# A change to a kernel

A Trainium2 kernel in raw Bass. Each change is traced through the code before it is run; then its result is given, and at the end why.

## The inputs

From the reference program:

~~~python
D_MODEL = 1024
BATCH = 1
SEQ = 512
DEPTH = 1
HEAD_DIM = 64
D_MIX = D_MODEL
NSA_HEADS = 8
NSA_KV_HEADS = 2
NSA_Q_PER_KV = NSA_HEADS // NSA_KV_HEADS
DIL_HEADS = 8
W_NSA = NSA_HEADS * HEAD_DIM
W_KV = NSA_KV_HEADS * HEAD_DIM
W_DIL = DIL_HEADS * HEAD_DIM
CMP_LEN = 32
CMP_STRIDE = 16
CMP_HIDDEN = 256
SEL_BLOCK = 64
SEL_TOP_N = 16
SWA_WINDOW = 512
DIL_PATTERNS = ((128, 1), (512, 4), (2048, 16))
BLOCK = 128
ROPE_THETA = 500000.0
ROPE_DIMS = HEAD_DIM // 4
RMS_EPS = 1e-6
NEG_INF = -1e30
FORCE_SCORE = 1e4
IN_SPLITS = (W_NSA,
             W_KV, W_KV,
             W_KV, W_KV,
             W_KV, W_KV,
             3 * NSA_HEADS,
             W_NSA,
             W_DIL, W_DIL, W_DIL,
             W_DIL)
D_IN = sum(IN_SPLITS)
kernel_name = "hymba_nsa_dilated_hybrid"
_drawn_inputs = setup_inputs
def setup_inputs(seed: int = 0) -> dict:
    key = jax.random.key(seed)
    ks = jax.random.split(key, 14)
    f32 = jnp.float32
    x = jax.random.normal(ks[0], (BATCH, SEQ, D_MODEL), f32)
    offs = jax.random.randint(ks[1], (BATCH, 1), 0, 4096, dtype=jnp.int32)
    positions = offs + jnp.arange(SEQ, dtype=jnp.int32)[None, :]
    pre_norm_g = 1.0 + 0.02 * jax.random.normal(ks[2], (DEPTH, D_MODEL), f32)
    w_in = jax.random.normal(ks[3], (DEPTH, D_MODEL, D_IN), f32) * D_MODEL ** -0.5
    cmp_k_pos = 0.1 * jax.random.normal(ks[4], (DEPTH, CMP_LEN, HEAD_DIM), f32)
    cmp_k_w1 = jax.random.normal(ks[5], (DEPTH, CMP_LEN * HEAD_DIM, CMP_HIDDEN), f32) * (CMP_LEN * HEAD_DIM) ** -0.5
    cmp_k_w2 = jax.random.normal(ks[6], (DEPTH, CMP_HIDDEN, HEAD_DIM), f32) * CMP_HIDDEN ** -0.5
    cmp_v_pos = 0.1 * jax.random.normal(ks[7], (DEPTH, CMP_LEN, HEAD_DIM), f32)
    cmp_v_w1 = jax.random.normal(ks[8], (DEPTH, CMP_LEN * HEAD_DIM, CMP_HIDDEN), f32) * (CMP_LEN * HEAD_DIM) ** -0.5
    cmp_v_w2 = jax.random.normal(ks[9], (DEPTH, CMP_HIDDEN, HEAD_DIM), f32) * CMP_HIDDEN ** -0.5
    w_out = jax.random.normal(ks[10], (DEPTH, D_MIX, D_MODEL), f32) * D_MIX ** -0.5
    post_norm_g = 1.0 + 0.02 * jax.random.normal(ks[11], (DEPTH, D_MODEL), f32)
    return {"x": x, "positions": positions, "pre_norm_g": pre_norm_g, "w_in": w_in,
            "cmp_k_pos": cmp_k_pos, "cmp_k_w1": cmp_k_w1, "cmp_k_w2": cmp_k_w2,
            "cmp_v_pos": cmp_v_pos, "cmp_v_w1": cmp_v_w1, "cmp_v_w2": cmp_v_w2,
            "w_out": w_out, "post_norm_g": post_norm_g}
def setup_inputs(seed=0):
    import zlib
    import numpy as np
    out = dict(_drawn_inputs(seed))
    spreads = {}
    factors = {'cmp_k_pos': 6.361, 'post_norm_g': 4.002}
    for name, (base, spread) in spreads.items():
        noise = np.random.default_rng([zlib.crc32(name.encode()), seed]).standard_normal(out[name].shape)
        drawn = base * np.exp(spread * noise) if base else spread * noise
        out[name] = __import__('jax').numpy.asarray(drawn.astype(out[name].dtype))
    for name, factor in factors.items():
        out[name] = (out[name] * factor).astype(out[name].dtype)
    return out
~~~

## The kernel

This version passes the check below. Parts that the changes do not touch are left out, as marked.

~~~python
from contextlib import ExitStack
import numpy as np
import concourse.bass as bass
from concourse import mybir
ALU = mybir.AluOpType
ACT = mybir.ActivationFunctionType
AX = mybir.AxisListType.X
F32 = mybir.dt.float32
F32R = mybir.dt.float32r
F16 = mybir.dt.float16
BF16 = mybir.dt.bfloat16
I32 = mybir.dt.int32
P = 128
S = 512
DM = 1024
HD = 64
NT = S // P
NC = DM // P
NSA_PAIRS = 4
DIL_PAIRS = 4
PAIRS = NSA_PAIRS + DIL_PAIRS
CL, CS, CH = 32, 16, 256
NB = (S - CL) // CS + 1
CP = 32
EPS = 1e-6
SCALE = HD ** -0.5
NEG = -1e30
BIG = 3e38
COL = dict(q_a=0, k_cmp=512, v_cmp=640, k_slc=768, v_slc=896, k_win=1024, v_win=1152, gate=1280,
           z_a=1304, q_b=1816, k_b=2328, v_b=2840, z_b=3352)
NG = 24
VSG = 2 * P + NG
C_ID, C_INV = 0, P
NF = HD // 4
C_CAUSAL = C_INV + NF
C_DIL = C_CAUSAL + S
C_CADD = C_DIL + S
C_CVAL = C_CADD + NT * CP
C_END = C_CVAL + NT * CP
TWO_PI = 2 * np.pi
TP1 = 6.28125
TP2 = float(np.round((TWO_PI - TP1) * 2 ** 20) / 2 ** 20)
TP3 = float(np.float32(TWO_PI - TP1 - TP2))
ROUND = 1.5 * 2 ** 23
PI_IN = 3.1415925
ROPE, COPY, SILU = "rope", "copy", "silu"
# ... lines 47 to 61 left out
def hymba_kernel(nc, x, positions, pre_g, w_in, ck_pos, ck_w1, ck_w2, cv_pos, cv_w1, cv_w2, w_out, post_g,
                 consts, out):
    tiles = weight_tiles()
    NW = len(tiles)
    NPH = NW - 12
    NZ = 4
    ZP = 8
    proj = [r for r in range(NW) if tiles[r][0] in ("proj", "pair")]
    t_of = {r: t for t, r in enumerate(proj)}
    NPRE = len(proj) - NZ
    ropes = [r for r in proj if tiles[r][2] == ROPE]
    rho_of = {r: n for n, r in enumerate(ropes)}
    R_VSG, R_VB, R_W1K, R_W1V = (tiles.index((kind, 0, None)) for kind in ("vsg", "vb", "w1k", "w1v"))
    R_QB = tiles.index(("proj", COL["q_b"], ROPE))
    R_KB = tiles.index(("proj", COL["k_b"], ROPE))
    G = 4 * (2 * NSA_PAIRS + DIL_PAIRS)
    ctx = ExitStack()
    with ctx:
        def sb(name, shape, dt=F32):
            return ctx.enter_context(nc.sbuf_tensor(name, shape, dt))
        def sem(name):
            return ctx.enter_context(nc.semaphore(name))
        def r32(ap):
            return ap.bitcast(F32R)
        cst = sb("cst", [P, C_END])
        ident = cst[:, C_ID:C_ID + P]
        inv = cst[:, C_INV:C_INV + NF]
# ... lines 89 to 103 left out
        stat = sb("stat", [P, 64])
# ... lines 105 to 110 left out
        def overlay(*specs):
            with ExitStack() as own:
                return [own.enter_context(nc.sbuf_tensor(n, [P, w], F32))[:, :] for n, w in specs]
# ... lines 114 to 120 left out
        FW = 16 * 2 * NB
        fkh, fkl, fvh, fvl, _, f_tmp, kc_t, vc_t, xf, xs, vt, rr, cos_t, sin_t = overlay(
            ("fkh", FW), ("fkl", FW), ("fvh", FW), ("fvl", FW), ("gap", 4 * (1024 - FW)), ("f_tmp", 1024),
            ("kc_t", S), ("vc_t", S), ("xf", 2 * S), ("xs", 2 * S), ("vt", S), ("rr", 2 * S),
            ("cos_t", S), ("sin_t", S))
# ... lines 126 to 132 left out
        PW = 1280
# ... lines 134 to 142 left out
        posf = startup[0:NT, P:2 * P]
        ang = startup[:, 256:256 + NT * NF].rearrange("p (t f) -> p t f", t=NT)
        trn = startup[:, 512:512 + 2 * NT * NF].rearrange("p (i t f) -> p i t f", i=2, t=NT)
        red = startup[:, 768:768 + 2 * NT * NF].rearrange("p (i t f) -> p i t f", i=2, t=NT)
        tok = startup[:, 1024:1024 + 2 * S].rearrange("p (i t a d) -> p i t a d", i=2, t=NT, a=2)
        xjunk = startup[:, 5632:5632 + DM]
        zf = zreg[:, :, :].rearrange("p a s -> p (a s)")
# ... lines 150 to 153 left out
        post = [zf[:, 640 + 32 * i:672 + 32 * i] for i in range(2)]
        h1s = [zf[0:2 * NB, 704 + 256 * i:960 + 256 * i] for i in range(2)]
        h1kt = zf[:, 1216:1216 + 4 * NB].rearrange("p (j n) -> p j n", j=2)
        h1vt = zf[:, 1344:1472].rearrange("p (j g n) -> p j g n", j=2, g=2)
        kbd_h = sb("kbd_h", [P, 2 * CP])
        kbd_l = sb("kbd_l", [P, 2 * CP])
        vbd = zf[0:2 * CP, 1856:1856 + P]
        ps = ctx.enter_context(nc.psum_tensor("ps", [P, 8, S], F32))
        x_load = [sem(f"x_load{t}") for t in range(NT)]
        c_load = sem("c_load")
        t_load = sem("t_load")
        p_load = sem("p_load")
        g_load = sem("g_load")
        k_load = sem("k_load")
        w_load = [sem(f"w_load{s}") for s in range(4)]
        w_hi, w_lo, w_used = sem("w_hi"), sem("w_lo"), sem("w_used")
        ssq, var, std, rstd, xn_done = sem("ssq"), sem("var"), sem("std"), sem("rstd"), sem("xn_done")
        pos_f, pos_t, angle, table_tok, table_tr, table = (sem("pos_f"), sem("pos_t"), sem("angle"), sem("table_tok"),
                                                         sem("table_tr"), sem("table"))
        tok_set = sem("tok_set")
        x_tr, h_hi, h_lo = sem("x_tr"), sem("h_hi"), sem("h_lo")
        t_evac, swapped, xs_zero = sem("t_evac"), [sem(f"swapped{s}") for s in range(2)], sem("xs_zero")
        rope_mul, rope_u, rope_add, rope_hi, rope_lo = (sem("rope_mul"), sem("rope_u"), sem("rope_add"),
                                                        sem("rope_hi"), sem("rope_lo"))
        zeroed = sem("zeroed")
        pos_tr, pos_cp = sem("pos_tr"), sem("pos_cp")
        f_built, f_hid, f_lod = sem("f_built"), sem("f_hid"), sem("f_lod")
        h1_silu, h1_tr, h1_cp, c_mm, c_hi, c_lo = (sem("h1_silu"), sem("h1_tr"), sem("h1_cp"), sem("c_mm"),
                                                   sem("c_hi"), sem("c_lo"))
        v_hi, v_rest, v_mid, v_done = sem("v_hi"), sem("v_rest"), sem("v_mid"), sem("v_done")
# ... lines 184 to 202 left out
        def off(qt):
            return P * qt * (qt + 1) // 2
        def width(r):
            return 2 * VSG if tiles[r][0] == "vsg" else DM
        def unit(U):
            if U < 2 * NSA_PAIRS:
                return U // 2, U % 2, 2 * (U % 2)
            i = U - 2 * NSA_PAIRS
            return NSA_PAIRS + i, 2 + i, 4 + 2 * i
        def qk_slot(n):
            if n < 3:
                return k_h[:, n - 1, :], k_l[:, n - 1, :]
            if n < 11:
                return q_h[:, n - 3, :], q_l[:, n - 3, :]
            return k_h[:, n - 9, :], k_l[:, n - 9, :]
        def mixed_after(U):
            if U < 2 * NSA_PAIRS:
                return U // 2 if U % 2 else None
            return U - NSA_PAIRS
        NU = 2 * NSA_PAIRS + DIL_PAIRS
        UZ = ZP * (NZ - 1) // 4
        def o_bank(U):
            return 6 if U < UZ else 6 + U % 2
        block = ctx.enter_context(nc.Block())
        @block.sync
        def _(sp):
# ... lines 229 to 262 left out
            def swap_halves(n):
                sp.wait_ge(t_evac, t_of[ropes[n]] + 1)
                if n == 0:
                    sp.wait_ge(xs_zero, 1)
                if n >= 2:
                    sp.wait_ge(rope_add, n - 1)
                half = HD // 8
                for base in (0, HD):
                    for a, b in ((base, base + half), (base + half, base)):
                        sp.dma_start(xs[a:a + half, n % 2, :], xf[b:b + half, n % 2, :]).then_inc(swapped[n % 2], 16)
            for r in range(NW):
# ... lines 274 to 277 left out
                load_weights(r)
            sp.wait_ge(w_used, NPH + NZ)
            sp.dma_start(gpost, post_g.partition_broadcast(P)).then_inc(g_load, 16)
            sp.wait_ge(pv_done, 4 * NU)
# ... lines 282 to 290 left out
        def _(pool):
            nc.gpsimd.memset(tok[:, 0], 0.0)
            nc.gpsimd.memset(tok[:, 1], 1.0).then_inc(tok_set, 1)
            for i, pos in enumerate((ck_pos, cv_pos)):
                for h in range(2):
# ... lines 296 to 305 left out
            nc.gpsimd.memset(xs[:, :, :], 0.0).then_inc(xs_zero, 1)
            pool.wait_ge(table, 2)
            for n, r in enumerate(ropes):
                pool.wait_ge(t_evac, t_of[r] + 1)
                if n >= 3:
                    pool.wait_ge(rope_lo, n - 2)
                dst = rr[:, n % 2, :] if n else kc_t
                nc.gpsimd.tensor_tensor(dst, xf[:, n % 2, :], cos_t, ALU.mult).then_inc(rope_u, 1)
            def mixed(o):
                mx = mix[:, o % 2, :]
                if o < NSA_PAIRS:
                    pool.wait_ge(o_read, 2 * o + 2)
                    nc.gpsimd.tensor_tensor(mx, mx, zreg[:, o, :], ALU.mult).then_inc(mix_z, 1)
                pool.wait_ge(m_hi, o + 1)
                nc.gpsimd.tensor_tensor(r32(q_l[:, o, :]), mx, q_h[:, o, :], ALU.subtract).then_inc(m_lo, 1)
            for U in range(NU):
                for i in range(2):
                    qt = 3 - i
                    N = P * (qt + 1)
                    pool.wait_ge(w_ready, 4 * U + i + 1)
                    for a in range(2):
                        pa = prob[:, U % 2, a, off(qt):off(qt) + N]
                        last = nc.gpsimd.tensor_tensor(
                            pa, pa, rw[:, U % 2, qt, a:a + 1].to_broadcast([P, N]), ALU.mult)
                    last.then_inc(pn_g, 1)
                if U >= 2 and mixed_after(U - 2) is not None:
                    mixed(mixed_after(U - 2))
            mixed(PAIRS - 2)
            mixed(PAIRS - 1)
            for t in range(NT):
                pool.wait_ge(r_load, 16 * NT)
                pool.wait_ge(y_mul, 2 * t + 1)
                nc.gpsimd.tensor_tensor(y_out[:, t, 0:S], y_out[:, t, 0:S], x_in[:, t, 0:S], ALU.add)\
                    .then_inc(y_add_g, 1)
        @block.scalar
        def _(act):
            act.dma_start(posi, positions.rearrange("b (t p) -> (b t) p", p=P)).then_inc(p_load, 16)
            act.dma_start(cst[:, 0:C_CAUSAL], consts[:, 0:C_CAUSAL]).then_inc(c_load, 16)
            act.dma_start(grow, pre_g.rearrange("(c p) -> c p", p=P)).then_inc(c_load, 16)
            act.wait_ge(angle, 1)
            act.wait_ge(tok_set, 1)
            for i in range(2):
                last = nc.scalar.activation(tok[:, i, :, :, 0:NF],
                                            red[:, i].unsqueeze(2).to_broadcast([P, NT, 2, NF]), ACT.Sin)
            last.then_inc(table_tok, 1)
            for i, dst in enumerate((sin_t, cos_t)):
                act.wait_ge(table_tr, 1)
                nc.scalar.activation(dst, ps[:, 5 + i, :], ACT.Copy).then_inc(table, 1)
            for t in range(NT):
                act.wait_ge(x_load[t], 16)
                if t:
                    act.wait_ge(ssq, t)
                nc.scalar.activation(xjunk, x_in[:, t, :], ACT.Square, accum_out=stat[:, t:t + 1]).then_inc(ssq, 1)
                act.wait_ge(var, t + 1)
                nc.scalar.activation(stat[:, 8 + t:9 + t], stat[:, 4 + t:5 + t], ACT.Sqrt).then_inc(std, 1)
            def split_high(r):
                act.wait_ge(w_load[r % 4], 32 * (r // 4 + 1))
                if r >= 2:
                    act.wait_ge(w_used, r - 1)
                n = width(r)
                nc.scalar.activation(r32(w_h[:, r % 2, 0:n]), raw[:, r % 4, 0:n], ACT.Copy).then_inc(w_hi, 1)
            split_high(0)
            for c in range(NC):
                act.wait_ge(x_tr, c + 1)
                if c == 0:
                    act.wait_ge(pos_cp, 3)
                nc.scalar.activation(r32(h_h[:, c, :]), ps[:, c, :], ACT.Copy, scale=gpre[:, c:c + 1])\
                    .then_inc(h_hi, 1)
            split_high(1)
            def evacuate(r):
                kind, base, how = tiles[r]
                t = t_of[r]
                act.wait_ge(w_used, r + 1)
                bank = ps[:, t % 2 if t < NPRE else 7, :]
                if how == ROPE:
                    n = rho_of[r]
                    if n >= 2:
                        act.wait_ge(rope_add, n - 1)
                    nc.scalar.activation(xf[:, n % 2, :], bank, ACT.Copy).then_inc(t_evac, 1)
                elif how == COPY:
                    nc.scalar.activation(vc_t, bank, ACT.Copy).then_inc(t_evac, 1)
                else:
                    z = t - 16
                    if z == 0:
                        act.wait_ge(co_mm, 4)
                    nc.scalar.activation(zreg[:, z, :], bank, ACT.Silu if t < NPRE else ACT.Copy)\
                        .then_inc(t_evac, 1)
            def rope_high(n):
                act.wait_ge(rope_add, n + 1)
                nc.scalar.activation(r32(qk_slot(n)[0]), rr[:, n % 2, :], ACT.Copy).then_inc(rope_hi, 1)
            def values(v, r0):
                act.wait_ge(w_used, r0 + 4)
                bank = ps[:, 4 + v, :]
                if r0 == R_VSG:
                    nc.scalar.activation(v3[:, 0:4, v, 0, :], bank[:, 0:2 * P].rearrange("p (u d) -> p u d", u=4),
                                         ACT.Copy)
                    nc.scalar.activation(gates[:, v, :], bank[:, 2 * P:VSG], ACT.Copy).then_inc(v_hi, 1)
                else:
                    nc.scalar.activation(v3[:, 4:12, v, 0, :], bank.rearrange("p (u d) -> p u d", u=8),
                                         ACT.Copy).then_inc(v_hi, 1)
            for r in range(NPH):
                split_high(r + 2)
                if r in t_of:
                    evacuate(r)
                if r - 1 in rho_of and rho_of[r - 1] >= 1:
                    rope_high(rho_of[r - 1])
                if r == 1:
                    act.wait_ge(f_built, 1)
                    nc.scalar.activation(r32(f_h[0]), f_tmp, ACT.Copy).then_inc(f_hid, 1)
                if r == 2:
                    act.wait_ge(f_built, 2)
                    nc.scalar.activation(r32(f_h[1]), f_tmp, ACT.Copy).then_inc(f_hid, 1)
                if r in (R_W1K + 6, R_W1V + 6):
                    i = 0 if r == R_W1K + 6 else 1
                    act.wait_ge(w_used, r + 1)
                    nc.scalar.activation(h1s[i], ps[0:2 * NB, 3, 0:CH], ACT.Silu).then_inc(h1_silu, 1)
                if r == R_VSG + 2:
                    act.wait_ge(c_mm, 1)
                    act.wait_ge(zeroed, 1)
                    for g in range(2):
                        rows = slice(HD * g, HD * g + HD)
                        last = nc.scalar.activation(r32(kbd_h[rows, CP * g:CP * g + NB]),
                                                    ps[rows, 3, 384 + NB * g:384 + NB * g + NB], ACT.Copy)
                    last.then_inc(c_hi, 1)
                if r in (R_VSG + 3, R_VB + 3):
# ... lines 431 to 439 left out
                if r == R_KB + 2:
                    for p in range(4):
                        act.wait_ge(cp_tr, p + 1)
                        nc.scalar.activation(pct[0:2 * CP, p, :], ps[0:2 * CP, 4 + p, :], ACT.Copy)\
                            .then_inc(cp_cp, 1)
                if r == R_KB + 3:
                    for p in range(4):
                        act.wait_ge(co_mm, p + 1)
                        nc.scalar.activation(oc[:, p, :], ps[:, 4 + p, :], ACT.Copy).then_inc(co_cp, 1)
            def exps(U, i):
                qt = 3 - i
                N = P * (qt + 1)
                for a in range(2):
                    act.wait_ge(s_masked, 8 * U + 2 * i + a + 1)
                    pa = prob[:, U % 2, a, off(qt):off(qt) + N]
                    nc.scalar.activation(pa, pa, ACT.Exp, bias=nmx[:, U % 2, qt, a:a + 1], scale=-1.0,
                                         accum_out=den[:, U % 2, qt, a:a + 1]).then_inc(p_exp, 1)
            def pt_high(U, i):
                N = P * (i + 1)
                for a in range(2):
                    m = (2 * i + a) % 4
                    act.wait_ge(pt_ready, 8 * U + 2 * i + a + 1)
                    if U:
                        act.wait_ge(pv_done, 4 * U + i - 3)
                    nc.scalar.activation(pt_h[:, a, off(i):off(i) + N], ps[:, 2 + m, 0:N], ACT.Copy).then_inc(pt_hi, 1)
            def mix_high(o):
                if o < NSA_PAIRS:
                    act.wait_ge(mix_z, o + 1)
                else:
                    act.wait_ge(o_read, o + NSA_PAIRS + 1)
                nc.scalar.activation(r32(q_h[:, o, :]), mix[:, o % 2, :], ACT.Copy).then_inc(m_hi, 1)
            for g in range(4):
                exps(0, g)
            evacuate(NPH)
            split_high(NPH + 2)
            for g in range(G):
                U, i = g // 4, g % 4
                if U + 1 < NU:
                    exps(U + 1, i)
                pt_high(U, i)
                if g % ZP == ZP - 1 and g // ZP < NZ - 1:
                    z = g // ZP + 1
                    evacuate(NPH + z)
                    split_high(NPH + z + 2)
                if g == ZP * (NZ - 1) + 1:
                    act.wait_ge(t_evac, len(proj))
                    nc.scalar.activation(zreg[:, PAIRS - NZ:PAIRS, :], zreg[:, PAIRS - NZ:PAIRS, :], ACT.Silu)\
                        .then_inc(z_silu, 1)
                if i == 3 and U >= 1 and mixed_after(U - 1) is not None:
                    mix_high(mixed_after(U - 1))
            mix_high(PAIRS - 1)
            for r in range(NPH + NZ + 2, NW):
                split_high(r)
            for t in range(NT):
                act.wait_ge(y_mm, t + 1)
                for h in range(2):
                    last = nc.scalar.activation(junk[:, S * h:S * h + S], ps[:, 2 * t + h, :], ACT.Square,
                                                accum_out=stat[:, 16 + 2 * t + h:17 + 2 * t + h])
                    last.then_inc(y_sq, 1)
                    act.wait_ge(y_sq, 2 * t + h + 1)
                act.wait_ge(y_var, t + 1)
                nc.scalar.activation(stat[:, 32 + t:33 + t], stat[:, 28 + t:29 + t], ACT.Sqrt).then_inc(y_std, 1)
        @block.vector
        def _(dve):
            V = nc.vector
            k = 0
            def link(ins):
                nonlocal k
                k += 1
                ins.then_inc(chain, 1)
                dve.wait_ge(chain, k)
            dve.wait_ge(p_load, 16)
            V.tensor_copy(posf, posi).then_inc(pos_f, 1)
            dve.wait_ge(pos_t, 1)
            link(V.tensor_tensor(ang, ps[:, 7, 400:400 + NT].unsqueeze(2).to_broadcast([P, NT, NF]),
                                 inv.unsqueeze(1).to_broadcast([P, NT, NF]), ALU.mult))
            for i in range(2):
                last = V.tensor_scalar(trn[:, i], ang, float(1 / TWO_PI), 0.25 * i, ALU.mult, ALU.add)
            link(last)
            link(V.tensor_scalar(trn, trn, ROUND, None, ALU.add))
            link(V.tensor_scalar(trn, trn, ROUND, None, ALU.subtract))
            both = ang.unsqueeze(1).to_broadcast([P, 2, NT, NF])
            link(V.scalar_tensor_tensor(red, trn, -TP1, both, ALU.mult, ALU.add))
            link(V.scalar_tensor_tensor(red, trn, -TP2, red, ALU.mult, ALU.add))
            link(V.scalar_tensor_tensor(red, trn, -TP3, red, ALU.mult, ALU.add))
            link(V.tensor_scalar(red[:, 1], red[:, 1], float(np.pi / 2), None, ALU.add))
            V.tensor_scalar(red, red, PI_IN, -PI_IN, ALU.min, ALU.max).then_inc(angle, 1)
            dve.wait_ge(pos_tr, 1)
            V.tensor_copy(gpre[:, :], ps[:, 7, 0:NC]).then_inc(pos_cp, 1)
            for i in range(2):
                V.tensor_copy(post[i], ps[:, 7, CL * (i + 1):CL * (i + 2)]).then_inc(pos_cp, 1)
            for t in range(NT):
                dve.wait_ge(ssq, t + 1)
                V.tensor_scalar(stat[:, 4 + t:5 + t], stat[:, t:t + 1], 1.0 / DM, EPS, ALU.mult, ALU.add)\
                    .then_inc(var, 1)
                dve.wait_ge(std, t + 1)
                link(V.reciprocal(stat[:, 12 + t:13 + t], stat[:, 8 + t:9 + t]))
                V.tensor_scalar(x_n[:, t, :], x_in[:, t, :], stat[:, 12 + t:13 + t], None, ALU.mult)\
                    .then_inc(xn_done, 1)
            def split_low(r):
                dve.wait_ge(w_hi, r + 1)
                n = width(r)
                V.tensor_tensor(r32(w_l[:, r % 2, 0:n]), raw[:, r % 4, 0:n], w_h[:, r % 2, 0:n], ALU.subtract)\
                    .then_inc(w_lo, 1)
            split_low(0)
            for c in range(NC):
                dve.wait_ge(h_hi, c + 1)
                V.scalar_tensor_tensor(r32(h_l[:, c, :]), ps[:, c, :], gpre[:, c:c + 1], h_h[:, c, :],
                                       ALU.mult, ALU.subtract).then_inc(h_lo, 1)
            split_low(1)
            def rope(n):
                dve.wait_ge(swapped[n % 2], 64 * (n // 2 + 1))
                V.tensor_tensor(xs[:, n % 2, :], xs[:, n % 2, :], sin_t, ALU.mult).then_inc(rope_mul, 1)
                dve.wait_ge(rope_mul, n + 1)
                dve.wait_ge(rope_u, n + 1)
                dst = rr[:, n % 2, :] if n else kc_t
                V.tensor_tensor(dst, dst, xs[:, n % 2, :], ALU.add).then_inc(rope_add, 1)
                if n:
                    dve.wait_ge(rope_hi, n)
                    hi, lo = qk_slot(n)
                    V.tensor_tensor(r32(lo), rr[:, n % 2, :], hi, ALU.subtract).then_inc(rope_lo, 1)
            def blocks(i):
                src = (kc_t, vc_t)[i]
                fv = f_tmp.rearrange("p (a j g c) -> p a j g c", a=2, j=8, g=2)
                if i:
                    dve.wait_ge(f_lod, 1)
                    dve.wait_ge(t_evac, 2)
                else:
                    dve.wait_ge(rope_add, 1)
                    dve.wait_ge(pos_cp, 3)
                for g in range(2):
                    rows = slice(HD * g, HD * g + HD)
                    sv_ = src[rows, :].rearrange("p (c j t) -> p t j c", j=8, t=2)
                    pv_ = post[i][rows, :].rearrange("p (a j t) -> p a t j", a=2, t=2)
                    for half in range(2):
                        for a in range(2):
                            last = V.tensor_tensor(
                                fv[HD * half:HD * half + HD, a, :, g, :],
                                sv_[:, half, :, a:a + NB],
                                pv_[:, a, half, :].unsqueeze(2).to_broadcast([HD, 8, NB]), ALU.add)
                last.then_inc(f_built, 1)
                dve.wait_ge(f_hid, i + 1)
                V.tensor_tensor(r32(f_l[i]), f_tmp, f_h[i], ALU.subtract).then_inc(f_lod, 1)
            def values_low(v, r0):
                vi = v + (4 if r0 == R_VB else 0)
                n, u0 = (2 * P, 0) if r0 == R_VSG else (S, 4)
                u1 = u0 + n // HD
                rest = vt[:, 0:n].rearrange("p (u d) -> p u d", d=HD)
# ... lines 588 to 590 left out
                V.tensor_tensor(rest, ps[:, 4 + v, 0:n].rearrange("p (u d) -> p u d", d=HD),
                                v3[:, u0:u1, v, 0, :], ALU.subtract).then_inc(v_rest, 1)
                dve.wait_ge(v_rest, vi + 1)
                V.tensor_copy(v3[:, u0:u1, v, 1, :], rest).then_inc(v_mid, 1)
# ... lines 595 to 597 left out
            for r in range(NPH):
# ... lines 599 to 603 left out
                if r == R_VSG + 1:
                    dve.wait_ge(h1_tr, 1)
                    V.tensor_copy(h1kt, ps[:, 3, CH:CH + 4 * NB].rearrange("p (j n) -> p j n", j=2)).then_inc(h1_cp, 1)
                if r == R_VSG + 2:
                    dve.wait_ge(c_hi, 1)
# ... lines 609 to 640 left out
                if r == R_KB - 1:
# ... lines 642 to 650 left out
                    csf = cs.rearrange("p t h c -> p (t h) c")
                    V.tensor_reduce(cden[:, 0, :], csf, AX, ALU.max).then_inc(cs_dve, 1)
                    dve.wait_ge(cs_dve, 2)
                    V.tensor_tensor(csf, csf, cden[:, 0, :].unsqueeze(2).to_broadcast([P, NT * 8, CP]),
                                    ALU.subtract).then_inc(cs_dve, 1)
                if r == R_KB:
                    dve.wait_ge(cs_exp, 1)
# ... lines 658 to 665 left out
                    V.tensor_tensor(csf, csf, cden[:, 1, :].unsqueeze(2).to_broadcast([P, NT * 8, CP]),
                                    ALU.mult).then_inc(cs_dve, 1)
            def mask(U, i):
                qt = 3 - i
                N = P * (qt + 1)
                bias = causal if U < 2 * NSA_PAIRS else dilated
                dve.wait_ge(s_ready, 4 * U + i + 1)
                if i == 0 and U >= 2:
                    dve.wait_ge(pt_ready, 8 * (U - 1))
                for a in range(2):
                    V.tensor_tensor_reduce(out=prob[:, U % 2, a, off(qt):off(qt) + N], in0=ps[:, a, 0:N],
                                           in1=bias[:, S - N:S], scale=-SCALE, scalar=BIG, op0=ALU.add,
                                           op1=ALU.min, accum_out=nmx[:, U % 2, qt, a:a + 1]).then_inc(s_masked, 1)
            def weigh(U, i):
                qt = 3 - i
                n = 4 * U + i
                dve.wait_ge(p_exp, 2 * n + 2)
                if i == 0 and U >= 2:
                    dve.wait_ge(pn_g, 2 * (U - 1))
                V.reciprocal(rw[:, U % 2, qt, :], den[:, U % 2, qt, :]).then_inc(p_rec, 1)
                dve.wait_ge(p_rec, n + 1)
                V.tensor_tensor(rw[:, U % 2, qt, :], rw[:, U % 2, qt, :], gw[:, U, qt, :], ALU.mult)\
                    .then_inc(w_ready, 1)
                if qt < 2:
                    dve.wait_ge(w_ready, n + 1)
                    N = P * (qt + 1)
                    for a in range(2):
                        pa = prob[:, U % 2, a, off(qt):off(qt) + N]
                        last = V.tensor_scalar(pa, pa, rw[:, U % 2, qt, a:a + 1], None, ALU.mult)
                    last.then_inc(pn_v, 1)
            def pt_low(U, i):
                N = P * (i + 1)
                for a in range(2):
                    m = (2 * i + a) % 4
                    dve.wait_ge(pt_hi, 8 * U + 2 * i + a + 1)
                    c = slice(off(i), off(i) + N)
                    V.tensor_tensor(pt_l[:, a, c], ps[:, 2 + m, 0:N], pt_h[:, a, c], ALU.subtract)\
                        .then_inc(pt_lo, 1)
            def collect(U):
                dve.wait_ge(pv_done, 4 * U + 4)
                bank = ps[:, o_bank(U), :]
                if U < 2 * NSA_PAIRS:
                    p = U // 2
                    mx = mix[:, p % 2, :]
                    if U % 2 == 0:
                        if p >= 2:
                            dve.wait_ge(m_hi, p - 1)
                            dve.wait_ge(m_lo, p - 1)
                        if p == 0:
                            dve.wait_ge(co_cp, 4)
                        V.tensor_tensor(mx, bank, oc[:, p, :], ALU.add).then_inc(o_read, 1)
                    else:
                        dve.wait_ge(o_read, U)
                        V.tensor_tensor(mx, bank, mx, ALU.add).then_inc(o_read, 1)
                else:
                    o = U - NSA_PAIRS
                    dve.wait_ge(m_hi, o - 1)
                    dve.wait_ge(m_lo, o - 1)
                    dve.wait_ge(z_silu, 1)
                    V.tensor_tensor(mix[:, o % 2, :], bank, zreg[:, o, :], ALU.mult).then_inc(o_read, 1)
            dve.wait_ge(co_mm, 4)
            dve.wait_ge(zeroed, 2)
            dve.wait_ge(gate_s, 1)
            for i in range(NT):
                mask(0, i)
                if i:
                    weigh(0, i - 1)
            split_low(NPH + 2)
            for g in range(G):
                U, i = g // 4, g % 4
                if i == 2 and U >= 1:
                    collect(U - 1)
                if U + 1 < NU:
                    mask(U + 1, i)
                if g:
                    pt_low((g - 1) // 4, (g - 1) % 4)
                if g + 3 < G:
                    weigh((g + 3) // 4, (g + 3) % 4)
                if g % ZP == ZP - 1 and g // ZP < NZ - 1:
                    split_low(NPH + g // ZP + 3)
            pt_low(NU - 1, NT - 1)
            collect(NU - 1)
            for r in range(NPH + NZ + 2, NW):
                split_low(r)
            dve.wait_ge(g_load, 16)
            dve.wait_ge(r_load, 16 * NT)
            for t in range(NT):
                dve.wait_ge(y_sq, 2 * t + 2)
                link(V.tensor_tensor(stat[:, 24 + t:25 + t], stat[:, 16 + 2 * t:17 + 2 * t],
                                     stat[:, 17 + 2 * t:18 + 2 * t], ALU.add))
                V.tensor_scalar(stat[:, 28 + t:29 + t], stat[:, 24 + t:25 + t], 1.0 / DM, EPS, ALU.mult, ALU.add)\
                    .then_inc(y_var, 1)
                dve.wait_ge(y_std, t + 1)
                link(V.reciprocal(stat[:, 36 + t:37 + t], stat[:, 32 + t:33 + t]))
                for h in range(2):
                    V.scalar_tensor_tensor(y_out[:, t, S * h:S * h + S], ps[:, 2 * t + h, :],
                                           stat[:, 36 + t:37 + t], gpost[:, S * h:S * h + S],
                                           ALU.mult, ALU.mult).then_inc(y_mul, 1)
                dve.wait_ge(y_mul, 2 * t + 2)
                V.tensor_tensor(y_out[:, t, S:DM], y_out[:, t, S:DM], x_in[:, t, S:DM], ALU.add)\
                    .then_inc(y_add_v, 1)
        @block.tensor
        def _(pe):
            T = nc.tensor
            pe.wait_ge(c_load, 32)
            pe.wait_ge(pos_f, 1)
            T.transpose(ps[:, 7, 400:400 + NT], posf, ident[0:NT, 0:NT]).then_inc(pos_t, 1)
            pe.wait_ge(table_tok, 1)
            for i in range(2):
                for t in range(NT):
                    last = T.transpose(ps[:, 5 + i, P * t:P * t + P], tok[:, i, t].rearrange("p a d -> p (a d)"), ident)
            last.then_inc(table_tr, 1)
            pe.wait_ge(k_load, 16 * 7)
            T.transpose(ps[:, 7, 0:NC], grow, ident[0:NC, 0:NC])
            for i in range(2):
                last = T.transpose(ps[:, 7, CL * (i + 1):CL * (i + 2)], posr[i], ident[0:CL, 0:CL])
            last.then_inc(pos_tr, 1)
            for t in range(NT):
                pe.wait_ge(xn_done, t + 1)
                for c in range(NC):
                    if t == 0 and c in (5, 6):
                        pe.wait_ge(table, c - 4)
                    if t == 0 and c == NC - 1:
                        pe.wait_ge(pos_cp, 3)
                    last = T.transpose(ps[:, c, P * t:P * t + P], x_n[:, t, P * c:P * c + P], ident)
                    if t == NT - 1:
                        last.then_inc(x_tr, 1)
            def three(dst, lh, ll, rh, rl, first, last):
                T.matmul(dst, r32(lh), r32(rh), start=first, stop=False)
                T.matmul(dst, r32(ll), r32(rh), start=False, stop=False)
                return T.matmul(dst, r32(lh), r32(rl), start=False, stop=last)
            def main(r):
                kind, j, how = tiles[r]
                pe.wait_ge(w_lo, r + 1)
                wh, wl = w_h[:, r % 2, :], w_l[:, r % 2, :]
                if kind in ("proj", "pair"):
                    t = t_of[r]
                    if t >= 2:
                        pe.wait_ge(t_evac, t - 1)
                    for c in range(NC):
                        if t == 0:
                            pe.wait_ge(h_lo, c + 1)
                        cc = slice(P * c, P * c + P)
                        last = three(ps[:, t % 2, :], wh[:, cc], wl[:, cc], h_h[:, c, :], h_l[:, c, :],
                                     c == 0, c == NC - 1)
                elif kind in ("w1k", "w1v"):
                    i = 0 if kind == "w1k" else 1
                    if j == 0:
                        pe.wait_ge(f_lod, i + 1)
                        if i:
                            pe.wait_ge(c_lo, 1)
                    for jj in range(4):
                        st = 4 * j + jj
                        fc = slice(2 * NB * st, 2 * NB * (st + 1))
                        wc = slice(CH * jj, CH * jj + CH)
                        last = three(ps[0:2 * NB, 3, 0:CH], f_h[i][:, fc], f_l[i][:, fc], wh[:, wc], wl[:, wc],
                                     st == 0, st == 15)
                elif kind in ("vsg", "vb"):
                    N = VSG if kind == "vsg" else S
                    if kind == "vb" and j == 0:
                        pe.wait_ge(co_cp, 4)
                    for t in range(NT):
                        tc = slice(P * t, P * t + P)
                        for jj in range(2):
                            c = 2 * j + jj
                            wc = slice(N * jj, N * jj + N)
                            last = three(ps[:, 4 + t, 0:N], h_h[:, c, tc], h_l[:, c, tc], wh[:, wc], wl[:, wc],
                                         c == 0, c == NC - 1)
                last.then_inc(w_used, 1)
            for r in range(NPH):
                main(r)
                if r in (R_VSG + 1, R_KB):
                    i = 0 if r == R_VSG + 1 else 1
                    pe.wait_ge(h1_silu, i + 1)
                    for j in range(2):
                        last = T.transpose(ps[:, 3, CH + 2 * NB * j:CH + 2 * NB * (j + 1)],
                                           h1s[i][:, P * j:P * j + P], ident[0:2 * NB, 0:2 * NB])
                    last.then_inc(h1_tr, 1)
                if r == R_VSG + 2:
                    pe.wait_ge(h1_cp, 1)
                    for j in range(2):
                        last = T.matmul(ps[:, 3, 384:384 + 2 * NB], w2k[:, j, :], h1kt[:, j, :],
                                        start=j == 0, stop=j == 1)
                    last.then_inc(c_mm, 1)
# ... lines 850 to 880 left out
            def scores(U, i):
                qt = 3 - i
                N = max(P * (qt + 1), 2 * P)
                p, kk, _ = unit(U)
                if 4 * U + i >= 1:
                    pe.wait_ge(s_masked, 8 * U + 2 * i)
                for ql, kr in ((q_h, k_h), (q_l, k_h), (q_h, k_l)):
                    for a in range(2):
                        rows = slice(HD * a, HD * a + HD)
                        last = T.matmul(ps[:, a, 0:N], r32(ql[rows, p, P * qt:P * qt + P]), r32(kr[rows, kk, 0:N]),
                                        start=ql is q_h and kr is k_h, stop=kr is k_l)
                last.then_inc(s_ready, 1)
            def z_part(z, c):
                r = NPH + z
                if c == 0:
                    pe.wait_ge(w_lo, r + 1)
                    if z:
                        pe.wait_ge(t_evac, NPRE + z)
                cc = slice(P * c, P * c + P)
                last = three(ps[:, 7, :], w_h[:, r % 2, cc], w_l[:, r % 2, cc], h_h[:, c, :], h_l[:, c, :],
                             c == 0, c == NC - 1)
                if c == NC - 1:
                    last.then_inc(w_used, 1)
            def transposes(U, i):
                kt = 3 - i
# ... lines 906 to 918 left out
            def outputs(U, i):
# ... lines 920 to 924 left out
                elif i == 0 and U:
                    pe.wait_ge(o_read, U if U <= UZ else U - 1)
                N = P * (i + 1)
                for part, pt in ((0, pt_h), (1, pt_h), (2, pt_h), (0, pt_l), (1, pt_l)):
# ... lines 929 to 954 left out
            def project_out(o, t, first, last):
                r = NPH + NZ + o
                tc = slice(P * t, P * t + P)
                for h in range(2):
                    hc = slice(S * h, S * h + S)
                    mm = three(ps[:, 2 * t + h, :], q_h[:, o, tc], q_l[:, o, tc], w_h[:, r % 2, hc],
                               w_l[:, r % 2, hc], first, last)
                return mm
            def wait_for_pair(o):
                pe.wait_ge(w_lo, NPH + NZ + o + 1)
                pe.wait_ge(m_lo, o + 1)
            pe.wait_ge(o_read, NU)
            for o in range(PAIRS - 2):
                wait_for_pair(o)
                for t in range(NT):
                    last = project_out(o, t, o == 0, False)
                last.then_inc(w_used, 1)
            a, b = PAIRS - 2, PAIRS - 1
            for o, t in ((a, 0), (a, 1), (b, 0), (a, 2), (b, 1), (a, 3), (b, 2), (b, 3)):
# ... lines 974 to 982 left out
    inv = np.float32(1.0) / (np.float32(500000.0) ** (np.arange(0, 2 * half, 2, dtype=np.float32) / np.float32(2 * half)))
# ... lines 984 to 990 left out
    tok = np.arange(P)[:, None, None] + P * np.arange(NT)[None, :, None]
# ... lines 992 to 996 left out
def kernel(**inputs):
# ... lines 998 to 1009 left out
    for name, a in arrays.items():
        args.append(nc.dram_tensor(name, a.shape, mybir.dt.from_np(a.dtype), kind="ExternalInput").ap())
    args.append(nc.dram_tensor("out_0", (1, S, DM), F32, kind="ExternalOutput").ap())
# ... lines 1013 to 1016 left out
~~~

## The check

Each version is built for the chip and then run in the instruction-level simulator with its race detector on. The run must end, and the outputs must be finite and agree with the reference within bounds. A version can fail by a data race, a semaphore race, a deadlock, NaN or inf, wrong values, a read of memory that it has not written, or a refusal by the build. The simulator fills memory that was never written with NaN and refuses most reads of bytes that still belong to an earlier tile.

## Change 1, to the kernel above

~~~diff
--- before.py
+++ after.py
@@ -168,7 +168,7 @@
         w_load = [sem(f"w_load{s}") for s in range(4)]
         w_hi, w_lo, w_used = sem("w_hi"), sem("w_lo"), sem("w_used")
         ssq, var, std, rstd, xn_done = sem("ssq"), sem("var"), sem("std"), sem("rstd"), sem("xn_done")
-        pos_f, pos_t, angle, table_tok, table_tr, table = (sem("pos_f"), sem("pos_t"), sem("angle"), sem("table_tok"),
+        pos_f, angle, table_tok, table_tr, table = (sem("pos_f"), sem("angle"), sem("table_tok"),
                                                          sem("table_tr"), sem("table"))
         tok_set = sem("tok_set")
         x_tr, h_hi, h_lo = sem("x_tr"), sem("h_hi"), sem("h_lo")
@@ -342,15 +342,6 @@
             act.dma_start(posi, positions.rearrange("b (t p) -> (b t) p", p=P)).then_inc(p_load, 16)
             act.dma_start(cst[:, 0:C_CAUSAL], consts[:, 0:C_CAUSAL]).then_inc(c_load, 16)
             act.dma_start(grow, pre_g.rearrange("(c p) -> c p", p=P)).then_inc(c_load, 16)
-            act.wait_ge(angle, 1)
-            act.wait_ge(tok_set, 1)
-            for i in range(2):
-                last = nc.scalar.activation(tok[:, i, :, :, 0:NF],
-                                            red[:, i].unsqueeze(2).to_broadcast([P, NT, 2, NF]), ACT.Sin)
-            last.then_inc(table_tok, 1)
-            for i, dst in enumerate((sin_t, cos_t)):
-                act.wait_ge(table_tr, 1)
-                nc.scalar.activation(dst, ps[:, 5 + i, :], ACT.Copy).then_inc(table, 1)
             for t in range(NT):
                 act.wait_ge(x_load[t], 16)
                 if t:
@@ -368,7 +359,7 @@
             for c in range(NC):
                 act.wait_ge(x_tr, c + 1)
                 if c == 0:
-                    act.wait_ge(pos_cp, 3)
+                    act.wait_ge(pos_cp, 4)
                 nc.scalar.activation(r32(h_h[:, c, :]), ps[:, c, :], ACT.Copy, scale=gpre[:, c:c + 1])\
                     .then_inc(h_hi, 1)
             split_high(1)
@@ -407,6 +398,21 @@
                 split_high(r + 2)
                 if r in t_of:
                     evacuate(r)
+                if r == 0:
+                    act.wait_ge(angle, 1)
+                    act.wait_ge(tok_set, 1)
+                    for i in range(2):
+                        last = nc.scalar.activation(tok[:, i, :, :, 0:NF],
+                                                    red[:, i].unsqueeze(2).to_broadcast([P, NT, 2, NF]), ACT.Sin)
+                    last.then_inc(table_tok, 1)
+                if r == 1:
+                    act.wait_ge(table_tr, 1)
+                    for i, dst in enumerate((sin_t, cos_t)):
+                        nc.scalar.activation(dst, ps[:, 5 + i, :], ACT.Copy).then_inc(table, 1)
+                if r in (R_W1K + 6, R_W1V + 6):
+                    i = 0 if r == R_W1K + 6 else 1
+                    act.wait_ge(w_used, r + 1)
+                    nc.scalar.activation(h1s[i], ps[0:2 * NB, 3, 0:CH], ACT.Silu).then_inc(h1_silu, 1)
                 if r - 1 in rho_of and rho_of[r - 1] >= 1:
                     rope_high(rho_of[r - 1])
                 if r == 1:
@@ -415,10 +421,6 @@
                 if r == 2:
                     act.wait_ge(f_built, 2)
                     nc.scalar.activation(r32(f_h[1]), f_tmp, ACT.Copy).then_inc(f_hid, 1)
-                if r in (R_W1K + 6, R_W1V + 6):
-                    i = 0 if r == R_W1K + 6 else 1
-                    act.wait_ge(w_used, r + 1)
-                    nc.scalar.activation(h1s[i], ps[0:2 * NB, 3, 0:CH], ACT.Silu).then_inc(h1_silu, 1)
                 if r == R_VSG + 2:
                     act.wait_ge(c_mm, 1)
                     act.wait_ge(zeroed, 1)
@@ -471,16 +473,15 @@
             for g in range(4):
                 exps(0, g)
             evacuate(NPH)
-            split_high(NPH + 2)
             for g in range(G):
                 U, i = g // 4, g % 4
                 if U + 1 < NU:
                     exps(U + 1, i)
                 pt_high(U, i)
+                if g % ZP == 2 and g // ZP < NZ:
+                    split_high(NPH + g // ZP + 2)
                 if g % ZP == ZP - 1 and g // ZP < NZ - 1:
-                    z = g // ZP + 1
-                    evacuate(NPH + z)
-                    split_high(NPH + z + 2)
+                    evacuate(NPH + g // ZP + 1)
                 if g == ZP * (NZ - 1) + 1:
                     act.wait_ge(t_evac, len(proj))
                     nc.scalar.activation(zreg[:, PAIRS - NZ:PAIRS, :], zreg[:, PAIRS - NZ:PAIRS, :], ACT.Silu)\
@@ -510,22 +511,9 @@
                 dve.wait_ge(chain, k)
             dve.wait_ge(p_load, 16)
             V.tensor_copy(posf, posi).then_inc(pos_f, 1)
-            dve.wait_ge(pos_t, 1)
-            link(V.tensor_tensor(ang, ps[:, 7, 400:400 + NT].unsqueeze(2).to_broadcast([P, NT, NF]),
-                                 inv.unsqueeze(1).to_broadcast([P, NT, NF]), ALU.mult))
-            for i in range(2):
-                last = V.tensor_scalar(trn[:, i], ang, float(1 / TWO_PI), 0.25 * i, ALU.mult, ALU.add)
-            link(last)
-            link(V.tensor_scalar(trn, trn, ROUND, None, ALU.add))
-            link(V.tensor_scalar(trn, trn, ROUND, None, ALU.subtract))
-            both = ang.unsqueeze(1).to_broadcast([P, 2, NT, NF])
-            link(V.scalar_tensor_tensor(red, trn, -TP1, both, ALU.mult, ALU.add))
-            link(V.scalar_tensor_tensor(red, trn, -TP2, red, ALU.mult, ALU.add))
-            link(V.scalar_tensor_tensor(red, trn, -TP3, red, ALU.mult, ALU.add))
-            link(V.tensor_scalar(red[:, 1], red[:, 1], float(np.pi / 2), None, ALU.add))
-            V.tensor_scalar(red, red, PI_IN, -PI_IN, ALU.min, ALU.max).then_inc(angle, 1)
             dve.wait_ge(pos_tr, 1)
             V.tensor_copy(gpre[:, :], ps[:, 7, 0:NC]).then_inc(pos_cp, 1)
+            V.tensor_copy(stat[:, 48:48 + NT], ps[:, 7, 400:400 + NT]).then_inc(pos_cp, 1)
             for i in range(2):
                 V.tensor_copy(post[i], ps[:, 7, CL * (i + 1):CL * (i + 2)]).then_inc(pos_cp, 1)
             for t in range(NT):
@@ -547,6 +535,20 @@
                 V.scalar_tensor_tensor(r32(h_l[:, c, :]), ps[:, c, :], gpre[:, c:c + 1], h_h[:, c, :],
                                        ALU.mult, ALU.subtract).then_inc(h_lo, 1)
             split_low(1)
+            dve.wait_ge(pos_cp, 4)
+            link(V.tensor_tensor(ang, stat[:, 48:48 + NT].unsqueeze(2).to_broadcast([P, NT, NF]),
+                                 inv.unsqueeze(1).to_broadcast([P, NT, NF]), ALU.mult))
+            for i in range(2):
+                last = V.tensor_scalar(trn[:, i], ang, float(1 / TWO_PI), 0.25 * i, ALU.mult, ALU.add)
+            link(last)
+            link(V.tensor_scalar(trn, trn, ROUND, None, ALU.add))
+            link(V.tensor_scalar(trn, trn, ROUND, None, ALU.subtract))
+            both = ang.unsqueeze(1).to_broadcast([P, 2, NT, NF])
+            link(V.scalar_tensor_tensor(red, trn, -TP1, both, ALU.mult, ALU.add))
+            link(V.scalar_tensor_tensor(red, trn, -TP2, red, ALU.mult, ALU.add))
+            link(V.scalar_tensor_tensor(red, trn, -TP3, red, ALU.mult, ALU.add))
+            link(V.tensor_scalar(red[:, 1], red[:, 1], float(np.pi / 2), None, ALU.add))
+            V.tensor_scalar(red, red, PI_IN, -PI_IN, ALU.min, ALU.max).then_inc(angle, 1)
             def rope(n):
                 dve.wait_ge(swapped[n % 2], 64 * (n // 2 + 1))
                 V.tensor_tensor(xs[:, n % 2, :], xs[:, n % 2, :], sin_t, ALU.mult).then_inc(rope_mul, 1)
@@ -566,7 +568,7 @@
                     dve.wait_ge(t_evac, 2)
                 else:
                     dve.wait_ge(rope_add, 1)
-                    dve.wait_ge(pos_cp, 3)
+                    dve.wait_ge(pos_cp, 4)
                 for g in range(2):
                     rows = slice(HD * g, HD * g + HD)
                     sv_ = src[rows, :].rearrange("p (c j t) -> p t j c", j=8, t=2)
@@ -730,7 +732,6 @@
                 mask(0, i)
                 if i:
                     weigh(0, i - 1)
-            split_low(NPH + 2)
             for g in range(G):
                 U, i = g // 4, g % 4
                 if i == 2 and U >= 1:
@@ -741,8 +742,8 @@
                     pt_low((g - 1) // 4, (g - 1) % 4)
                 if g + 3 < G:
                     weigh((g + 3) // 4, (g + 3) % 4)
-                if g % ZP == ZP - 1 and g // ZP < NZ - 1:
-                    split_low(NPH + g // ZP + 3)
+                if g % ZP == 2 and g // ZP < NZ:
+                    split_low(NPH + g // ZP + 2)
             pt_low(NU - 1, NT - 1)
             collect(NU - 1)
             for r in range(NPH + NZ + 2, NW):
@@ -769,12 +770,7 @@
             T = nc.tensor
             pe.wait_ge(c_load, 32)
             pe.wait_ge(pos_f, 1)
-            T.transpose(ps[:, 7, 400:400 + NT], posf, ident[0:NT, 0:NT]).then_inc(pos_t, 1)
-            pe.wait_ge(table_tok, 1)
-            for i in range(2):
-                for t in range(NT):
-                    last = T.transpose(ps[:, 5 + i, P * t:P * t + P], tok[:, i, t].rearrange("p a d -> p (a d)"), ident)
-            last.then_inc(table_tr, 1)
+            T.transpose(ps[:, 7, 400:400 + NT], posf, ident[0:NT, 0:NT])
             pe.wait_ge(k_load, 16 * 7)
             T.transpose(ps[:, 7, 0:NC], grow, ident[0:NC, 0:NC])
             for i in range(2):
@@ -783,10 +779,8 @@
             for t in range(NT):
                 pe.wait_ge(xn_done, t + 1)
                 for c in range(NC):
-                    if t == 0 and c in (5, 6):
-                        pe.wait_ge(table, c - 4)
                     if t == 0 and c == NC - 1:
-                        pe.wait_ge(pos_cp, 3)
+                        pe.wait_ge(pos_cp, 4)
                     last = T.transpose(ps[:, c, P * t:P * t + P], x_n[:, t, P * c:P * c + P], ident)
                     if t == NT - 1:
                         last.then_inc(x_tr, 1)
@@ -834,6 +828,13 @@
                 last.then_inc(w_used, 1)
             for r in range(NPH):
                 main(r)
+                if r == 1:
+                    pe.wait_ge(table_tok, 1)
+                    for i in range(2):
+                        for t in range(NT):
+                            last = T.transpose(ps[:, 5 + i, P * t:P * t + P],
+                                               tok[:, i, t].rearrange("p a d -> p (a d)"), ident)
+                    last.then_inc(table_tr, 1)
                 if r in (R_VSG + 1, R_KB):
                     i = 0 if r == R_VSG + 1 else 1
                     pe.wait_ge(h1_silu, i + 1)
~~~

### Trace

1. Hunks in order.
 - Semaphores: `pos_t` is dropped.
 - ACT start: the Sin pair (`tok`, `table_tok`) and the two table copies (banks 5 and 6 to `sin_t`, `cos_t`, `table`) leave the start.
 - ACT h split: the `pos_cp` wait goes from 3 to 4.
 - ACT r loop: Sin runs at r = 0 after `evacuate(0)`. The copies run at r = 1 after `evacuate(1)`. `h1s` Silu moves ahead of `rope_high`.
 - ACT g loop: `split_high(NPH+2..NPH+5)` moves to g = 2, 10, 18, 26.
 - DVE start: the angle chain leaves; a copy of `ps[:, 7, 400:404]` to `stat[:, 48:52]` is added, a fourth `pos_cp`.
 - DVE after `split_low(1)`: the angle chain lands, reading `stat`.
 - DVE `blocks`: waits `pos_cp` 4. The g loop moves `split_low` to match ACT.
 - PE start: the position transpose loses its increment, the table transposes leave, and the `table` waits at c = 5, 6 leave. c = 7 waits `pos_cp` 4.
 - PE r loop: the table transposes land after `main(1)`.

2. Position values. Does the new `stat` copy read finished PSUM? DVE waits `pos_tr` 1, attached to the last of the bank 7 transposes. The Trainium skill's PSUM page says matmuls start and complete in program order, so the position transpose is complete too. `ps[:, 7, 400:404]` does not meet columns 0:8 or 32:96. The copy writes fp32 to SBUF, which is legal. `stat` columns 48 to 51 are clear of the printed uses, which end at 39. `inv` comes with `c_load`, awaited by PE before `pos_tr`, so that removed path is replaced.

3. Count of `pos_cp`: gpre 1, stat 1, post 2, giving 4. All three waiters ask for 4, so none passes early. PE waits for it before x transposes reach bank 7 at c = 7.

4. Banks 5 and 6. The x transposes now fill them with no table data present. Do the later table transposes overwrite x data still needed? `main(0)` waits `h_lo` up to 8, and each `h_lo` follows the matching `h_hi`, so banks 0 to 7 are consumed before `main(1)` ends. The next printed writers of banks 4 to 7 are the vsg tiles, much later; ACT copies the tables at r = 1, before `split_high(4)`, which `main(4)` needs. That side is ordered.

5. Deadlock at the start. ACT r = 0: `split_high(2)` needs `w_used` 1, from `main(0)`; `evacuate(0)` needs the same; then `angle` 1. DVE reaches `angle` after `split_low(1)`, which needs `w_hi` 2, given before the r loop. PE `main(1)` needs `w_lo` 2, then `table_tok`. ACT r = 1: `split_high(3)` needs `w_used` 2, from `main(1)`, then `table_tr`, which PE gives after `table_tok`. No cycle.

6. Readers of the tables. `cos_t` is read by Pool after `pool.wait_ge(table, 2)`. `sin_t` is read by DVE in `rope`: `dve.wait_ge(swapped[n % 2], 64 * (n // 2 + 1))`, then `V.tensor_tensor(xs[:, n % 2, :], xs[:, n % 2, :], sin_t, ALU.mult)`. The wait on `rope_u`, which would carry `table` 2 through Pool, comes only after that multiply. Does anything else order the write of `sin_t` before it?

7. Before the change the chain was: both ACT table copies, later ACT `evacuate(0)` giving `t_evac` 1, SP swap DMAs, `swapped[0]` 64, DVE. ACT is strict FIFO, so the copies stood ahead of `t_evac` 1. After the change `evacuate(0)` runs at r = 0 and the copies at r = 1. `blocks(1)` waits `t_evac` 2 for `vc_t`, so k_cmp is evacuation 1. SP's `sp.wait_ge(t_evac, t_of[ropes[n]] + 1)` for n = 0 passes at 1, with no table behind it.

8. Other edges into `rope(0)`. SP also waits `xs_zero` 1, which Pool increments before its own wait on `table`, so no order comes from there. DVE's loop head is left out, but its latest possible place can be bounded. ACT at r = 1 waits `f_built` 1, given by `blocks(0)`, which waits `rope_add` 1, given by `rope(0)`. `split_high(4)` is after that wait. So `rope(0)` must run before any `split_low(4)`, and at best behind `w_hi` 4. `w_hi` 4 comes from `split_high(3)`, the first act of ACT's r = 1 trip, ahead of `evacuate(1)` and of the table copies. `t_evac` 2 is also ahead of them. Even an unseen SP wait on `w_used` 3 would only place the swap after the PE table transposes, not after ACT's copies. Only a direct wait on `table`, or on something after it, would close this; no printed DVE line has one, and the few unseen lines at the loop head cannot be read.

9. Concrete schedule: `main(0)` ends, `t_evac` 1, the four swap DMAs run (4 × 16 = 64). Meanwhile PE does `main(1)`, the eight table transposes, and ACT the copy of bank 5. DVE's multiply and ACT's copy to `sin_t` have no edge between them. The read may meet unwritten bytes or may happen to come late; the accesses stay unordered either way. For n ≥ 1, DVE has already waited `rope_u` 1 in `rope(0)`, so only the first trip is exposed.

10. `h1s` Silu move: `w_used` r+1 rests on `main(r)`, and `rope_high(rho_of[r-1])` comes just after; neither produces the other's input. No fault.

11. g loop. `evacuate(NPH)` precedes the loop, so `split_high(NPH+2)` at g = 2 finds `w_used` NPH+1. At g = 10 it needs NPH+2, had at g = 7 by `evacuate(NPH+1)`. At g = 18 it needs NPH+3, had at g = 15. At g = 26 it needs NPH+4, had at g = 23. The tail starts at NPH+6, so every tile is split once, in order, on both engines. The `z_part` call sites are left out, but each evacuation already demands the same counts.

12. `startup` lines for `ang`, `trn`, `red`, `tok` live longer now. Their base is left out. If it is the base of the overlay, columns up to 2048 meet `fkh`, `fkl` and `fvh`; `fkh` is first written at ACT r = 1 after `table_tr`, which follows the `tok` reads, and the other two are written after it. Nothing printed writes them sooner.

13. Weighing: the counts, banks and weight splits hold. The one gap is DVE's first multiply by `sin_t`, whose order had rested on ACT issuing the copies before `evacuate(0)`. It is missing on every schedule as a dependency, so the detector is expected to report a race on `sin_t`, ahead of any NaN from unwritten bytes.

Verdict before the run: it fails with a data race (chance of passing: 8 in 100).

### Result

The version failed with a data race.

~~~text
RaceCondition: Single-core race (core 0)
READ(sin_t) without proper synchronization with prior op WRITE(sin_t) which is Activation instruction #28, but this READ is only synchronized with Activation instructions through #26.
Prior Instruction I-538 : ACT Activation wait:S[table_tr]>=1 out=[dt.float32@sin_t_set:[[512, 128], [1, 512]]] in=[dt.float32@ps_set+2560:[[4096, 128], [1, 512]], 0, 1, 0] func=ActivationFunctionType.Copy  update:S[table]++1
Current Instruction I-1405 : DVE TensorTensor wait:S[swapped0]>=64 out=[dt.float32@xs_set:[[1024, 128], [1, 512]]] in=[dt.float32@xs_set:[[1024, 128], [1, 512]], dt.float32@sin_t_set:[[512, 128], [1, 512]]] op=AluOpType.mult  update:S[rope_mul]++1
~~~

## Trying a fix

Steps 6 to 9 found it. I-538, Activation #28, is the bank 5 copy (`ps_set+2560`) into `sin_t`; I-1405 is the first `rope` multiply, waiting only `swapped0` 64. Its Activation knowledge ends at #26. The repair must supply `table` 1 before that multiply.

~~~diff
--- before.py
+++ after.py
@@ -551,4 +551,5 @@
             V.tensor_scalar(red, red, PI_IN, -PI_IN, ALU.min, ALU.max).then_inc(angle, 1)
             def rope(n):
+                dve.wait_ge(table, 1)
                 dve.wait_ge(swapped[n % 2], 64 * (n // 2 + 1))
                 V.tensor_tensor(xs[:, n % 2, :], xs[:, n % 2, :], sin_t, ALU.mult).then_inc(rope_mul, 1)
~~~

The first `table` increment belongs to the `sin_t` copy, so the multiply is ordered after it; the second follows on the same engine. No cycle appears: the copies need `table_tr`, hence `main(1)` and `w_lo` 2, and they stand before ACT's `f_built` wait, which needs `rope(0)`. Pool's wait for 2 already covers `cos_t`. The remaining risk is a hidden fault in left-out lines, such as overlays of `startup` meeting the longer-lived table data. Chance of passing: 88 in 100.

The patched version passed the check.

The pass confirms that the missing wait was the whole fault the check saw. It also bears out that there is no deadlock at the left-out loop head, which the forecast took without reading; the patched version was not run on a chip. The patch cures the fault: the first multiply can no longer overlap the `sin_t` copy, and in later trips the wait is already met. No hunk was tested alone.

## Why change 1 failed

The rule comes from the message and from the Trainium skill's overview: engines run independently, and only a semaphore orders them. Before the change these lines were protected indirectly, since the `t_evac` increment that releases SP's swap DMAs came after both copies on ACT. A chip could multiply by stale or half-written sines. The actual damage there is not run.

The trace in hindsight. The forecast was right. Steps 6 to 8 decided it, and step 8's bound, "at best behind `w_hi` 4", fits "through #26".

Step 3 is false in "All three waiters": four waits ask for `pos_cp` 4, namely ACT, PE, `blocks(0)` and the new one before the angle chain. The conclusion there stands.

Step 7's "k_cmp is evacuation 1" is borne out by the message: `evacuate(1)` stands directly before the `sin_t` copy, so it is #27, and a swap that waited for it would have ordered the multiply through #27. Step 8 left the loop head unread; the result settles that no unseen wait there closes the gap. Step 12 supposed a base for `startup`; the patched version keeps that placement and passed in the simulator.

To carry over. When a producer is moved later on its engine, list every reader that was ordered only by a later increment of that same engine, and check that a wait before its first read, direct or through other engines, still orders each reader behind the moved producer.
